# A change to a kernel

A Trainium2 kernel in Tile. Each change is traced through the code before it is run; then its result is given, and at the end why.

## The inputs

From the reference program:

~~~python
D_MODEL = 1024
BATCH = 1
SEQ = 2048
DEPTH = 1
MIX_WIDTH = D_MODEL
SB_WIDTH = D_MODEL // 2
SB_HEADS = 8
SB_HEAD_DIM = SB_WIDTH // SB_HEADS
POOL_WIDTH = MIX_WIDTH - SB_WIDTH
POOL_WINDOWS = (2, 4, 8, 16)
POOL_GROUPS = len(POOL_WINDOWS)
POOL_GROUP_DIM = POOL_WIDTH // POOL_GROUPS
IN_WIDTH = 3 * SB_WIDTH + POOL_WIDTH
D_FF = -(-8 * D_MODEL // (3 * 256)) * 256
Q_BLOCK = 128
N_MOD = 6
EPS = 1e-6
kernel_name = "hybrid_stickbreak_pool_block"
_drawn_inputs = setup_inputs
def setup_inputs(seed: int = 0) -> dict:
    key = jax.random.key(seed)
    ks = jax.random.split(key, 16)
    f32 = jnp.float32
    def nrm(k, shape, fan_in):
        return jax.random.normal(k, shape, f32) * fan_in ** -0.5
    def gain(k):
        return 1.0 + 0.05 * jax.random.normal(k, (DEPTH, D_MODEL), f32)
    return {
        "x": jax.random.normal(ks[0], (BATCH, SEQ, D_MODEL), f32),
        "c": jax.random.normal(ks[1], (BATCH, D_MODEL), f32),
        "w_cond": nrm(ks[2], (DEPTH, D_MODEL, N_MOD * D_MODEL), D_MODEL),
        "b_cond": 0.01 * jax.random.normal(ks[3], (DEPTH, N_MOD * D_MODEL), f32),
        "g_mix_pre": gain(ks[4]),
        "g_mix_post": gain(ks[5]),
        "w_in": nrm(ks[6], (DEPTH, D_MODEL, IN_WIDTH), D_MODEL),
        "w_pool": nrm(ks[7], (DEPTH, POOL_GROUPS, POOL_GROUP_DIM, POOL_GROUP_DIM), POOL_GROUP_DIM),
        "pool_scale": 1.0 + 0.1 * jax.random.normal(ks[8], (DEPTH, POOL_WIDTH), f32),
        "w_out": nrm(ks[9], (DEPTH, MIX_WIDTH, D_MODEL), MIX_WIDTH),
        "g_ffn_pre": gain(ks[10]),
        "g_ffn_post": gain(ks[11]),
        "w_gate": nrm(ks[12], (DEPTH, D_MODEL, D_FF), D_MODEL),
        "w_up": nrm(ks[13], (DEPTH, D_MODEL, D_FF), D_MODEL),
        "w_down": nrm(ks[14], (DEPTH, D_FF, D_MODEL), D_FF),
    }
def setup_inputs(seed=0):
    import zlib
    import numpy as np
    out = dict(_drawn_inputs(seed))
    spreads = {}
    factors = {'b_cond': 3.724}
    for name, (base, spread) in spreads.items():
        noise = np.random.default_rng([zlib.crc32(name.encode()), seed]).standard_normal(out[name].shape)
        drawn = base * np.exp(spread * noise) if base else spread * noise
        out[name] = __import__('jax').numpy.asarray(drawn.astype(out[name].dtype))
    for name, factor in factors.items():
        out[name] = (out[name] * factor).astype(out[name].dtype)
    return out
~~~

## The kernel

This version passes the check below. Parts that the changes do not touch are left out, as marked.

~~~python
import itertools
from contextlib import ExitStack
import concourse.bass as bass
import concourse.tile as tile
from concourse import mybir
from concourse.masks import make_identity
from concourse._compat import with_exitstack
F32 = mybir.dt.float32
F32R = mybir.dt.float32r
AF = mybir.ActivationFunctionType
ALU = mybir.AluOpType
ET = mybir.EngineType
PSUM = bass.MemoryType.PSUM
DRAM = bass.MemoryType.DRAM
P = 128
S = 2048
D = 1024
KC = D // P
HK = KC // 2
HEADS = 8
DH = 64
SBW = 512
NG = 4
DFF = 2816
NF = DFF // P
TB = 512
NTB = S // TB
NT = S // P
EPS = 1e-6
NEG = -1e30
LAG = 2
OFF = 7
ZB, WB = 3, 2
FT = {"sr": 4, "p1": 1, "u2": 2, "u3": 2, "u4": 1, "cu": 2, "s": 6, "gs": 3, "tr": 4, "gf": 1}
PAIRS, HELD = 6, 4
RB = PAIRS - 1
LOAD_AT = (-20, -8)
SPLIT_AT = ((-14, -11, -8, -5), (-8, -6, -4, -2))
@with_exitstack
def block_kernel(ctx, tc, x, c, w_cond, b_cond, g_mix_pre, g_mix_post, w_in, w_pool,
# ... lines 41 to 43 left out
    of = out[0]
# ... lines 45 to 47 left out
    def raw(ap):
        return ap.bitcast(F32)
    def split(hi, lo, src, low=nc.vector):
        nc.scalar.copy(hi, src)
        low.tensor_tensor(lo, src, raw(hi), ALU.subtract)
    def rows(w):
        return w.rearrange("(kc p) n -> p kc n", p=P)
    def mm3(ps, terms, first=True, last=True):
        n = len(terms)
        for i, ((lh, ll), (rh, rl)) in enumerate(terms):
            nc.tensor.matmul(ps, lh, rh, start=first and i == 0, stop=False)
            nc.tensor.matmul(ps, lh, rl, start=False, stop=False)
            nc.tensor.matmul(ps, ll, rh, start=False, stop=last and i == n - 1)
    def open_pool(stack, name, bufs=1, side=None):
        kw = {"side": side} if side else {}
        return stack.enter_context(tc.tile_pool(name=name, bufs=bufs, reuse_waits="tile", **kw))
    dram = ctx.enter_context(tc.tile_pool(name="dram", bufs=1, space=DRAM))
    const = ctx.enter_context(tc.tile_pool(name="const", bufs=1))
    def dt(name, shape):
        return dram.tile(shape, F32, tag=name, name=name)
# ... lines 68 to 81 left out
    ident = const.tile([P, P], F32, tag="ident", name="ident")
    make_identity(nc, ident)
    mhalf = const.tile([P, 1], F32, tag="mhalf", name="mhalf")
    nc.vector.memset(mhalf, -0.5)
    mods = {n: const.tile([P, KC], F32, tag=n, name=n) for n in ("am", "bm", "af", "bf")}
    fx = None
    def ft(tag, name, shape=(P, TB)):
        return fx.tile(list(shape), F32, tag=tag, bufs=FT[tag], name=name)
    def rstd_of(pool, ss, name):
        v = pool.tile([P, 1], F32, tag="rs_v", bufs=2, name=f"{name}_v")
        nc.vector.tensor_scalar(v, ss, 1.0 / D, EPS, ALU.mult, ALU.add)
        r = pool.tile([P, 1], F32, tag="rs_r", bufs=4, name=f"{name}_r")
        nc.gpsimd.tensor_tensor(r, v, mhalf, ALU.pow)
        return r
    def modulated_t(pool, new_ps, xs, a, b, name):
        for half in range(2):
# ... lines 98 to 101 left out
            h32 = ft("tr", f"{name}_h{half}", (P, 4, P)) if pool is fx else pool.tile([P, 4, P], F32, tag="h32", bufs=4, name=f"{name}_h{half}")
            for j in range(4):
                kc = 4 * half + j
                if half:
                    nc.scalar.activation(h32[:, j, :], pt[:, j * P:(j + 1) * P], AF.Identity,
                                         bias=b[:, kc:kc + 1], scale=a[:, kc:kc + 1])
                else:
                    nc.vector.tensor_scalar(h32[:, j, :], pt[:, j * P:(j + 1) * P],
                                            a[:, kc:kc + 1], b[:, kc:kc + 1], ALU.mult, ALU.add)
            yield slice(4 * half, 4 * half + 4), h32
    ph1 = ExitStack()
    order = ExitStack()
    order.enter_context(tc.manual_schedule(engines={ET.PE, ET.Activation, ET.DVE, ET.Pool}))
    psp = ctx.enter_context(tc.tile_pool(name="ps1", bufs=2, space=PSUM, reuse_waits="tile"))
    c1 = open_pool(ph1, "c1")
    wst = open_pool(ph1, "wst", bufs=2)
    up = open_pool(ph1, "up")
    def psum(tag, bufs, name):
        return psp.tile([P, TB], F32, tag=tag, bufs=bufs, name=name)
    turn = [0]
    def mm_ps(name, alone=False):
        turn[0] += 1
        return z_ps(name) if turn[0] % 2 and not alone else psum("mm", 1, name)
    z_ps = lambda name: psum("z", ZB, name)
    t_ps = lambda name: psum("wt", WB, name)
    av_ps = lambda name: psum("av", 2, name)
    ident_r = c1.tile([P, P], F32R, tag="ident_r", name="ident_r")
    nc.vector.tensor_copy(ident_r, ident)
    ones = c1.tile([P, P], F32, tag="ones", name="ones")
    nc.vector.memset(ones, 1.0)
    one = ones[:, 0:1]
    ones_r = c1.tile([P, P], F32R, tag="ones_r", name="ones_r")
    nc.vector.tensor_copy(ones_r, ones)
    neg32 = c1.tile([P, P], F32, tag="neg32", name="neg32")
# ... lines 136 to 138 left out
    neg_r = c1.tile([P, P], F32R, tag="neg_r", name="neg_r")
    nc.vector.tensor_copy(neg_r, neg32)
    rcnt = c1.tile([P, 16], F32, tag="rcnt", name="rcnt")
    for j in range(16):
        nc.gpsimd.memset(rcnt[:, j:j + 1], 1.0 / (j + 1))
    colv = c1.tile([P, 68], F32, tag="colv", name="colv")
    cs = c1.tile([P, KC], F32, tag="cs", name="cs")
    halo = [c1.tile([P, 16], F32, tag=f"halo{g}", name=f"halo{g}") for g in range(NG)]
# ... lines 147 to 151 left out
    hc = open_pool(pro, "hc", side="right")
    tokp = open_pool(pro, "tok", bufs=2, side="right")
    condst = ExitStack()
    cond = open_pool(condst, "cond", bufs=2, side="right")
    ht = {}
    lows = []
    c_sb = cond.tile([P, KC], F32, tag="c", bufs=1, name="c_sb")
    nc.sync.dma_start(c_sb, c[0].rearrange("(p kc) -> p kc", p=P))
    vrows = cond.tile([P, P], F32, tag="vrows", bufs=1, name="vrows")
# ... lines 161 to 163 left out
    nc.sync.dma_start(vrows[64:68, :], pool_scale[0].rearrange("(r q) -> r q", q=P))
    nc.scalar.activation(cs, c_sb, AF.Sigmoid)
    nc.vector.tensor_tensor(cs, cs, c_sb, ALU.mult)
    tv = t_ps("tv")
    nc.tensor.transpose(tv[:, 0:68], vrows[0:68, :], ident[0:68, 0:68])
    nc.vector.tensor_copy(colv, tv[:, 0:68])
    wc_rows = w_cond.rearrange("(p kc) n -> p kc n", p=P)
    def cond_load(part, kc, wc):
        nc.sync.dma_start(wc, wc_rows[:, kc, part * D:(part + 1) * D])
        return wc
    def cond_step(acc, kc, wc):
        if kc == 0:
            nc.vector.tensor_scalar_mul(acc, wc, cs[:, 0:1])
        else:
            nc.vector.scalar_tensor_tensor(acc, wc, cs[:, kc:kc + 1], acc, ALU.mult, ALU.add)
    def new_wc(name):
        return cond.tile([P, D], F32, tag="wc", bufs=4, name=name)
    def new_acc(part):
        return cond.tile([P, D], F32, tag="acc", bufs=2, name=f"acc{part}")
    def column_part(acc, part, dst):
        ps = t_ps(f"cp{part}")
        for kc in range(KC):
            nc.tensor.matmul(ps[:, kc:kc + 1], acc[:, kc * P:(kc + 1) * P], ones[:, 0:1],
                             start=True, stop=True)
        nc.vector.tensor_tensor(dst, ps[:, 0:KC], colv[:, part * KC:(part + 1) * KC], ALU.add)
    def plus_one_times(dst, g0):
        nc.vector.scalar_tensor_tensor(dst, dst, 1.0, colv[:, g0:g0 + KC], ALU.add, ALU.mult)
    def gate_part(acc, part, g_post, dst):
        hi, lo = (tokp.tile([P, D], F32R, tag=tag, name=f"gs{part}{tag}") for tag in ("xt", "xs"))
# ... lines 193 to 195 left out
        for _ in range(4):
            yield
        for half in range(2):
            cols = slice(half * TB, (half + 1) * TB)
            ps = z_ps(f"gp{part}_{half}")
            nc.tensor.matmul(ps, ones_r, hi[:, cols], start=True, stop=False)
            nc.tensor.matmul(ps, ones_r, lo[:, cols], start=False, stop=True)
            nc.vector.tensor_tensor(g[:, cols], g[:, cols], ps, ALU.mult)
        nc.sync.dma_start(dst, g)
    last_sum = {}
    def cond_sums(part, acc):
        if part in (2, 5):
            b = cond.tile([1, D], F32, tag="brow", bufs=1, name=f"br{part}")
            nc.sync.dma_start(b, b_cond[0:1, part * D:(part + 1) * D])
        for kc in range(KC):
# ... lines 211 to 213 left out
            else:
                nc.scalar.mul(wc, wc, cs[:, kc:kc + 1])
                other = wc if kc == 6 else other
                if kc == 7:
                    nc.gpsimd.tensor_tensor(wc, wc, other, ALU.add)
                    last_sum[part] = wc
            if kc == 0 and part in (2, 5):
                nc.vector.tensor_tensor(acc[0:1, :], acc[0:1, :], b, ALU.add)
            yield
    def cond_end(part, acc):
        yield
        yield
        nc.vector.tensor_tensor(acc, acc, last_sum.pop(part), ALU.add)
        for _ in range(1 if part in (2, 5) else 4):
            yield
        if part in (2, 5):
            yield from gate_part(acc, part, *((g_mix_post, gmd) if part == 2 else (g_ffn_post, gfd)))
        else:
            column_part(acc, part, mods["bf" if part == 3 else "af"])
            if part == 4:
                plus_one_times(mods["af"], 56)
    def rest_of_cond():
        end = iter(())
        for part in (2, 3, 4, 5):
            acc = new_acc(part)
            for _ in cond_sums(part, acc):
                next(end, None)
                yield
            for _ in end:
                pass
            end = cond_end(part, acc)
        for _ in end:
            yield
    def normed_rows(tb, j, xs=None):
        t0 = tb * TB + j * P
        xt = tokp.tile([P, D], F32, tag="xt", name=f"xt{tb}_{j}")
        ss = tokp.tile([P, 1], F32, tag="ss", name=f"ss{tb}_{j}")
        if xs is None:
            xs = tokp.tile([P, D], F32, tag="xs", name=f"xs{tb}_{j}")
# ... lines 253 to 262 left out
    def tokens(tb, k, cols=slice(0, TB)):
        if tb == 1:
            both = ht[1][k // HK]
            return both[:, 0, k % HK, cols], both[:, 1, k % HK, cols]
        return ht[tb][0][:, k, cols], ht[tb][1][:, k, cols]
    def new_tokens(tb):
        pool = {0: ha, 2: hb, 3: ha}[tb]
        ht[tb] = (pool.tile([P, KC, TB], F32R, tag="hi", name=f"hth{tb}"),
                  pool.tile([P, KC, TB], F32R, tag="lo", name=f"htl{tb}"))
    def put_tokens(tb, j, xs):
        hi, lo = ht[tb]
# ... lines 274 to 276 left out
            def low(h=hi[:, kcs, cols], l=lo[:, kcs, cols], src=h32, eng=eng):
                nc.scalar.copy(h, src)
                eng.tensor_tensor(l, src, raw(h), ALU.subtract)
# ... lines 280 to 285 left out
    def token_ops(tb):
        new_tokens(tb)
        xs = normed_rows(tb, 0)
        yield
        for j in range(4):
            nxt = normed_rows(tb, j + 1) if j < 3 else None
            yield from put_tokens(tb, j, xs)
            xs = nxt
    def store_qk(tb, ps, dst, name):
        pool, tag, bufs = (tokp, "e", 2) if tb < 2 else (wst, "e", 1)
        both = pool.tile([P, 2, TB], F32R, tag=tag, bufs=bufs, name=f"{name}_{tb}")
        split(both[:, 0], both[:, 1], ps)
        nc.sync.dma_start(dst[tb].rearrange("l p t -> p l t"), raw(both))
    def pool_ops(tb, ps, g):
        win = 2 << g
        u = up.tile([P, 16 + TB], F32, tag="u", name=f"u{g}_{tb}")
        m = None
        if tb > 1:
            m = up.tile([P, TB], F32, tag="um", name=f"um{g}_{tb}")
        def take():
            if m is None:
                nc.scalar.copy(u[:, 16:], ps)
            else:
                nc.scalar.mul(u[:, 16:], ps, 1.0 / win)
                nc.scalar.copy(m, ps)
            if tb == 2:
                nc.scalar.mul(u[:, 0:16], halo[g], 1.0 / win)
            else:
                nc.gpsimd.tensor_copy(u[:, 0:16], halo[g])
            nc.gpsimd.tensor_copy(halo[g], u[:, TB:TB + 16])
        yield take
        prev, step, ahead, n = u, 1, 1, 0
        while step < win:
            cur = up.tile([P, 16 + TB], F32, tag=f"us{n % 2}", name=f"us{g}_{tb}_{step}")
# ... lines 320 to 322 left out
        if m is None:
            m = up.tile([P, TB], F32, tag="um", name=f"um{g}_{tb}")
        def mean():
            if tb > 1:
                nc.gpsimd.tensor_tensor(m, prev[:, 16:], m, ALU.subtract)
                nc.sync.dma_start(mtd[tb][4 + g], m)
                return
            nc.vector.scalar_tensor_tensor(m, prev[:, 16:], 1.0 / win, u[:, 16:], ALU.mult, ALU.subtract)
            if tb == 0:
                first = up.tile([P, 16], F32, tag="uf", name=f"uf{g}")
                nc.vector.tensor_tensor(first[:, 0:win], prev[:, 16:16 + win], rcnt[:, 0:win], ALU.mult)
                nc.vector.tensor_tensor(m[:, 0:win], first[:, 0:win], u[:, 16:16 + win], ALU.subtract)
            nc.sync.dma_start(mtd[tb][4 + g], m)
# ... lines 336 to 338 left out
    def run_small():
        if urgent:
            urgent.pop(0)()
        elif small:
            op = next(small[0], None)
            if op is None:
                small.pop(0)
                run_small()
            else:
                op()
    base = {"q": 0, "k": SBW, "u": 3 * SBW}
    def chunk_load(chunk, th, pair=None):
        kind, m = chunk
        nm = f"w{kind}{m}_{th}"
        w32 = wst.tile([P, KC, P], F32, tag="w32", name=f"{nm}_32")
        n0 = base[kind] + m * P
        nc.sync.dma_start(w32, rows(w_in)[:, :, n0:n0 + P])
        return (w32, *(pair or (wsp.tile([P, KC, P], F32R, tag="wh", name=f"{nm}_h"),
                                wsp.tile([P, KC, P], F32R, tag="wl", name=f"{nm}_l"))))
    def chunk_split(c, part):
        ks = slice(2 * part, 2 * part + 2)
        split(c[1][:, ks, :], c[2][:, ks, :], c[0][:, ks, :], nc.gpsimd)
# ... lines 361 to 368 left out
        for at in sorted(at for at in todo if at < 0):
            for n, part in todo[at]:
                loaded[n] = chunk_load(chunks[n], th)
        for i, (n, tb) in enumerate(tasks):
# ... lines 373 to 392 left out
    def take_chunk(chunk, tb, ps):
        kind, m = chunk
        if kind == "u":
            ops = pool_ops(tb, ps, m)
            urgent.append(next(ops))
            small.append(ops)
        else:
            urgent.append(lambda: store_qk(tb, ps, (qd if kind == "q" else kd)[m], f"{kind}{m}"))
    def v_pieces(wvs, pool):
        for tb in (1, 0, 2, 3):
            for j in range(4):
                ps = mm_ps(f"v{tb}_{j}")
                cols = slice(j * P, (j + 1) * P)
                for k in range(KC):
                    mm3(ps, [(tokens(tb, k, cols), (wvs[0][:, k, :], wvs[1][:, k, :]))],
                        first=k == 0, last=k == KC - 1)
                    if k == KC - 1:
                        urgent.append(lambda a=(tb, j, ps, pool): store_v(*a))
                    run_small()
                    yield
    def store_v(tb, j, ps, pool):
        ve = tokp.tile([P, HEADS, 2, DH], F32R, tag="e", bufs=2, name=f"ve{tb}_{j}")
        split(ve[:, :, 0, :], ve[:, :, 1, :], ps.rearrange("p (h d) -> p h d", d=DH))
        nc.sync.dma_start(vd[tb][j * P:(j + 1) * P], raw(ve.rearrange("p h l d -> p h (l d)")))
    def drain_small():
        while small or urgent:
            run_small()
    def weave(main, sides):
        done = [0] * len(sides)
        for n, _ in enumerate(main):
            for i, (ops, first, every) in enumerate(sides):
                if n >= first + done[i] * every:
                    done[i] += 1
                    next(ops, None)
        for ops, _, _ in sides:
            for _ in ops:
                pass
    chunks = [("q", 0), ("k", 0), ("q", 1), ("u", 0), ("k", 1), ("u", 1), ("q", 2), ("u", 2), ("k", 2),
              ("u", 3), ("q", 3), ("k", 3)]
    early = [hb.tile([P, 4, D], F32, tag=tag, name=f"early_{tag}") for tag in ("hi", "lo")]
# ... lines 433 to 435 left out
    turned = hc.tile([P, KC, TB], F32, tag="hi", name="turned")
    wcs = hc.tile([P, 4, 2, TB], F32, tag="lo", name="wcs")
    loaded = []
    def row_load(tb, j):
        t0 = tb * TB + j * P
        nc.sync.dma_start(early[tb][:, j, :], xf[t0:t0 + P, :])
        return early[tb][:, j, :]
# ... lines 443 to 445 left out
    acc0 = new_acc(0)
    sums = z_ps("am")
    row = cond.tile([1, TB], F32, tag="brow", bufs=1, name="am_row")
    acc1 = cond.tile([P, 2, TB], F32, tag="acc", bufs=2, name="acc1")
    halves = [slice(half * TB, (half + 1) * TB) for half in range(2)]
    def turn_rows(j):
        for half in range(2):
            pt = t_ps(f"x0_{j}_pt{half}")
            for k in range(4):
                nc.tensor.transpose(pt[:, k * P:(k + 1) * P], ready[j][:, (4 * half + k) * P:(4 * half + k + 1) * P], ident)
            dst = turned[:, 4 * half:4 * half + 4, j * P:(j + 1) * P]
            src = pt.rearrange("p (k t) -> p k t", t=P)
            if half:
                nc.scalar.copy(dst, src)
            else:
                nc.vector.tensor_copy(dst, src)
    def sums_load(half, pair):
        two = wcs[:, pair]
        nc.sync.dma_start(two, wc_rows[:, 2 * pair:2 * pair + 2, halves[half]])
        wc = cond.tile([P, 2, TB], F32, tag="wc", bufs=4, name=f"wc1_{half}_{pair}")
        nc.sync.dma_start(wc, wc_rows[:, 2 * pair:2 * pair + 2, D + half * TB:D + (half + 1) * TB])
        return two, wc
    def sums_step(half, pair, two, wc):
        for kk in range(2):
            kc = 2 * pair + kk
            cond_step(acc0[:, halves[half]], kc, two[:, kk])
            if not half:
                nc.tensor.matmul(sums[0:1, :], cs[:, kc:kc + 1], wc[:, kk], start=kc == 0, stop=kc == KC - 1)
            elif not kk:
                cond_step(acc1[:, 0], kc, wc[:, kk])
            else:
                nc.scalar.mul(wc[:, kk] if pair else acc1[:, 1], wc[:, kk], cs[:, kc:kc + 1])
                if pair:
                    nc.gpsimd.tensor_tensor(acc1[:, 1], acc1[:, 1], wc[:, kk], ALU.add)
    def sums_end(half):
        ks = slice(4 * half, 4 * half + 4)
        if not half:
            nc.scalar.copy(row, sums[0:1, :])
        else:
            nc.vector.tensor_tensor(acc1[:, 0], acc1[:, 0], acc1[:, 1], ALU.add)
        ps = t_ps(f"am_columns{half}")
        for kc in range(4 * half, 4 * half + 4):
            nc.tensor.matmul(ps[:, KC + kc:KC + kc + 1], acc0[:, kc * P:(kc + 1) * P], ones[:, 0:1], start=True, stop=True)
# ... lines 489 to 496 left out
        nc.vector.tensor_tensor(am, ps[:, ks], colv[:, KC + 4 * half:KC + 4 * half + 4], ALU.add)
        nc.vector.scalar_tensor_tensor(am, am, 1.0, colv[:, 48 + 4 * half:52 + 4 * half], ALU.add, ALU.mult)
    def modulate(tb, kc, src):
        hi, lo = tokens(tb, kc)
        a, b = mods["am"][:, kc:kc + 1], mods["bm"][:, kc:kc + 1]
        h32 = tokp.tile([P, TB], F32, tag="h32", bufs=4, name=f"h{tb}_{kc}")
        nc.scalar.activation(hi, src, AF.Identity, bias=b, scale=a)
        nc.vector.tensor_scalar(h32, src, a, b, ALU.mult, ALU.add)
        (nc.gpsimd, nc.vector)[kc % 2].tensor_tensor(lo, h32, raw(hi), ALU.subtract)
    def modulate0(*ks):
        for kc in ks:
            modulate(0, kc, turned[:, kc, :])
    def turn1(kc):
        pt = t_ps(f"x1_{kc}")
        for j in range(4):
            nc.tensor.transpose(pt[:, j * P:(j + 1) * P], early1[j][:, kc * P:(kc + 1) * P], ident)
        modulate(1, kc, pt)
    first_ps = {}
    first_banks = {(0, 0): ("mm", 1), (0, 1): ("av", 2), (1, 1): ("av", 2)}
    def first_products(n, tb, *ks):
        if (n, tb) not in first_ps:
            first_ps[n, tb] = psum(*first_banks.get((n, tb), ("z", ZB)), f"first{n}_{tb}")
        ps = first_ps[n, tb]
        for k in ks:
            mm3(ps, [((loaded[n][1][:, k, :], loaded[n][2][:, k, :]), tokens(tb, k))], first=k == 0, last=k == KC - 1)
        if ks[-1] == KC - 1:
            take_chunk(chunks[n], tb, ps)
    coming = [sums_load(0, pair) for pair in range(4)]
# ... lines 525 to 530 left out
    loaded.append(chunk_load(chunks[2], 0, [tokp.tile([P, KC, P], F32R, tag="xs", name=f"third{n}") for n in "hl"]))
    coming += [sums_load(1, pair) for pair in range(2, 4)]
    ht[1] = [hb.tile([P, 2, HK, TB], F32R, tag="hi", name="ht1a")]
# ... lines 534 to 548 left out
    chunk_split(loaded[1], 3)
    for scale in scales:
        scale()
    sums_step(1, 0, *coming[0])
    first_products(1, 0, 2, 3)
# ... lines 554 to 574 left out
    ht[1].append(hc.tile([P, 2, HK, TB], F32R, tag="lo", name="ht1b"))
    loaded.append(chunk_load(chunks[3], 0, [tokp.tile([P, KC, P], F32R, tag="xt", name=f"fourth{n}") for n in "hl"]))
# ... lines 577 to 582 left out
    spare = hc.tile([P, 4, D], F32, tag="hi", name="spare")
    rest = rest_of_cond()
    for n in range(3):
        for ks in ((4, 5), (6, 7)):
            first_products(n, 1, *ks)
            run_small()
            next(rest)
            if n < 2:
                chunk_split(loaded[3], 2 * n + ks[0] // 6)
    tasks = [(n, tb) for n in range(3, len(chunks)) for tb in range(2)]
    wvs = []
    def v_weight_ops():
        condst.close()
        pool = open_pool(pro, "wv", bufs=2, side="right")
        wvs.extend((pool, pool.tile([P, KC, SBW], F32R, tag="wvh", bufs=1, name="wvh"),
                    pool.tile([P, KC, SBW], F32R, tag="wvl", bufs=1, name="wvl")))
# ... lines 599 to 610 left out
    def pool_map_ops():
# ... lines 612 to 615 left out
        for g in range(NG):
            wp.append([pool.tile([P, P], F32R, tag=f"wp{n}{g}", bufs=1, name=f"wp{n}{g}") for n in "hl"])
            pt = t_ps(f"wpt{g}")
            nc.tensor.transpose(pt[:, 0:P], p32[:, g], ident)
            nc.vector.tensor_scalar_mul(p32[:, g], pt[:, 0:P], colv[:, 64 + g:65 + g])
# ... lines 621 to 623 left out
    def out_weight_ops():
        w32 = hc.tile([P, KC, TB], F32, tag="hi", name="wo32")
        parts = hc.tile([P, 2, 4, TB], F32R, tag="lo", name="wo_parts")
        jobs = [(k, half) for k in (4, 5, 6, 7, 0, 1, 2, 3) for half in range(2)]
        def load(i):
            k, half = jobs[i]
            nc.sync.dma_start(w32[:, i % KC], w_out[k * P:(k + 1) * P, half * TB:(half + 1) * TB])
        def store(i):
            k, half = jobs[i]
            for l in range(2):
                nc.sync.dma_start(wod[k][l][:, half * TB:(half + 1) * TB], raw(parts[:, l, i % 4]))
        for i in range(4):
            load(i)
        for _ in range(4):
            yield
        pss = {}
        for i in range(len(jobs) + 1):
# ... lines 641 to 647 left out
            if i in pss:
                split(parts[:, 0, (i - 2) % 4], parts[:, 1, (i - 2) % 4], pss[i])
                store(i - 2)
                yield
            if i and jobs[i - 1][0] >= 4:
                pss[i + 1] = av_ps(f"wf{i}")
                mm3(pss[i + 1], [(wp[jobs[i - 1][0] - 4], (parts[:, 0, (i - 1) % 4], parts[:, 1, (i - 1) % 4]))])
                yield
    wp = []
    first_filler = chunk_load(("q", 0), 1)
    def first_filler_ops():
        for part in range(4):
            chunk_split(first_filler, part)
            yield
    weave(v_pieces(wvs[1:], wvs[0]), [(token_ops(2), 30, 3), (token_ops(3), 62, 3), (pool_map_ops(), 2, 2), (out_weight_ops(), 34, 2), (first_filler_ops(), 20, 4)])
    drain_small()
    pro.close()
    att = open_pool(ph1, "att", bufs=2)
    qkp = open_pool(ph1, "qk", bufs=2)
    kv = {}
    def block_loads(h, tb):
        hp, j = h // 2, h % 2
        r = slice(j * DH, (j + 1) * DH)
        kt = qkp.tile([P, TB], F32R, tag="kt", bufs=6, name=f"kt{h}_{tb}")
        vt = att.tile([P, 4, P], F32R, tag="vt", bufs=6, name=f"vt{h}_{tb}")
        kv[h, tb] = kt, vt
        qt = qkp.tile([P, 2, TB], F32R, tag="qt", name=f"qt{h}_{tb}")
        for l in range(2):
            half = slice(l * DH, (l + 1) * DH)
            nc.sync.dma_start(raw(qt[half]), qd[hp][tb][:, r, :].rearrange("l d t -> d l t"))
            nc.sync.dma_start(raw(kt[half]), kd[hp][tb][l, r, :])
        nc.sync.dma_start(raw(vt), vd[tb][:, h, :].rearrange("(b p) e -> p b e", p=P))
        return qt
    qts, prevs, avs, wss = {}, {}, {}, {}
    scans = []
    def weights_step(u, i):
        h, tb, sc = u
        diag = sc == tb
        kt, qt = kv[h, sc][0], qts[h, tb]
        L = (i + 1) * P if diag else TB
        nm = f"{h}_{tb}_{sc}_{i}"
        z = z_ps(f"z{nm}")
        keys = kt[:, 0:L]
        nc.tensor.matmul(z[:, 0:L], qt[:, 0, i * P:(i + 1) * P], keys, start=True, stop=False)
        nc.tensor.matmul(z[:, 0:L], qt[:, 1, i * P:(i + 1) * P], keys, start=False, stop=not diag)
        if diag:
            nc.tensor.matmul(z[:, i * P:L], ident_r, neg_r, start=False, stop=True)
        sg = att.tile([P, TB], F32, tag="sg", bufs=5, name=f"sg{nm}")
        nc.scalar.activation(sg[:, 0:L], z[:, 0:L], AF.Sigmoid, scale=0.125)
        nc.scalar.activation(z[:, 0:L], z[:, 0:L], AF.Sigmoid, scale=-0.125)
        scans.append((u, i, z, sg, L, nm))
    def scan_step(u, i, z, sg, L, nm):
        diag = u[1] == u[2]
        pr = att.tile([P, TB + 1], F32, tag="pr", bufs=6, name=f"pr{nm}")
        if diag:
            nc.gpsimd.memset(pr[:, L:L + 1], 1.0)
        else:
            nc.gpsimd.tensor_copy(pr[:, L:L + 1], prevs[i][:, 0:1])
        nc.vector.tensor_tensor_scan(pr[:, 0:L][:, ::-1], z[:, 0:L][:, ::-1], sg[:, 0:L],
                                     one if diag else prevs[i][:, 0:1], ALU.mult, ALU.bypass)
        w = att.tile([P, TB], F32, tag="w", bufs=OFF + 4, name=f"w{nm}")
        nc.gpsimd.tensor_tensor(w[:, 0:L], sg[:, 0:L], pr[:, 1:L + 1], ALU.mult)
        prevs[i] = pr
        wss.setdefault(u, []).append(w)
    def turn_step(u, b):
        h, tb, sc = u
        i0 = b if sc == tb else 0
        lo0 = i0 * P
        nm = f"{h}_{tb}_{sc}_{b}"
        wt = t_ps(f"wt{nm}")
        for i in range(i0, 4):
            nc.tensor.transpose(wt[:, i * P:(i + 1) * P], wss[u][i][:, b * P:(b + 1) * P], ident)
        wh = att.tile([P, TB], F32R, tag="wth", bufs=4, name=f"wth{nm}")
        wl = att.tile([P, TB], F32R, tag="wtl", bufs=4, name=f"wtl{nm}")
        split(wh[:, lo0:], wl[:, lo0:], wt[:, lo0:])
        return wh, wl, lo0
    def values_step(u, b, wh, wl, lo0):
        h, tb, sc = u
        hp, j = h // 2, h % 2
        first = sc == tb and b == 0
        last = sc == 0 and b == 3
        if first:
            avs[h, tb] = av_ps(f"av{h}_{tb}")
        av = avs[h, tb]
        vb = kv[h, sc][1][:, b, :]
        nc.tensor.matmul(av[:, lo0:], vb, wh[:, lo0:], start=first, stop=False)
        nc.tensor.matmul(av[:, lo0:], vb, wl[:, lo0:], start=False, stop=last)
        if last:
            end = (h, tb) == (HEADS - 1, NTB - 1)
            o1 = (up if end else wsp).tile([P, TB], F32, tag="um" if end else "o1", bufs=1, name=f"o1_{h}_{tb}")
            nc.scalar.copy(o1, av)
            for part, dst in enumerate((mtd, mld)):
                (nc.scalar if end else nc.sync).dma_start(dst[tb][hp, j * DH:(j + 1) * DH, :], o1[part * DH:(part + 1) * DH])
    def unit_loads(u):
        h, tb, sc = u
        if sc == tb:
            qts[h, tb] = block_loads(h, tb)
    chunks = []
    for hp in range(4):
        chunks += [("q", hp), ("k", hp)]
        chunks += [("u", g) for g in {1: (0, 1), 3: (2, 3)}.get(hp, ())]
    def fillers():
        yield from pieces(1, chunks, tasks, [first_filler])
        while small or urgent:
            run_small()
            yield
# ... lines 754 to 756 left out
    N_PIECES = 9 * 2 * len(chunks) + 10
# ... lines 758 to 760 left out
    HB_FREE = N_PIECES - 10 - 18 + 1
    END = 78
    START = 34
    for _ in range(START):
        next(fill)
    taken = START
    attending = True
    steps = [(u, i) for u in units for i in range(4)]
    def wo_load():
        nonlocal wo_next
        for l in range(2):
            nc.sync.dma_start(raw(wo[wo_next][l]), wod[wo_next][l])
        wo_next += 1
    SEQUENCE = [sb * NT // 2 + half * 4 + i for sb in range(2) for i in range(4) for half in range(2)]
    mixed = {}
    banks = itertools.cycle([("z", ZB)] * ZB + [("mm", 1)] + [("wt", WB)] * WB + [("av", 2)] * 2)
    f_ps = lambda name: psum(*next(banks), name)
    def mix_load(T):
        tb, cols = T // 4, slice((T % 4) * P, (T % 4 + 1) * P)
        m32 = (wst if T in SEQUENCE[:2] else op0).tile([P, KC, P], F32, tag="w32", name=f"m32_{T}")
        nc.sync.dma_start(m32, mtd[tb][:, :, cols].rearrange("k p t -> p k t"))
        if T in SEQUENCE[:2]:
            if not l32s:
                both = wst.tile([P, 2, TB], F32R, tag="e", bufs=1, name="l32s")
                l32s.extend(raw(both[:, n]).rearrange("p (k t) -> p k t", k=HK) for n in range(2))
            l32 = l32s.pop(0)
        else:
            l32 = wsp.tile([P, HK, P], F32, tag="o1", bufs=1, name=f"l32_{T}")
        nc.sync.dma_start(l32, mld[tb][:, :, cols].rearrange("k p t -> p k t"))
        return T, m32, l32
    def mix_add(T, m32, l32):
        nc.gpsimd.tensor_tensor(m32[:, 0:HK], m32[:, 0:HK], l32, ALU.add)
        return T, m32
    def mix_split(T, m32):
        mh = wsp.tile([P, KC, P], F32R, tag="wh", name=f"mh_{T}")
        ml = wsp.tile([P, KC, P], F32R, tag="wl", name=f"ml_{T}")
        for half in range(2):
            ks = slice(4 * half, 4 * half + 4)
            split(mh[:, ks], ml[:, ks], m32[:, ks])
        return T, mh, ml
    def mix_products(T, mh, ml):
        pss = []
        for nh in range(2):
            cs2 = slice(nh * TB, (nh + 1) * TB)
            pss.append(f_ps(f"mix{T}_{nh}"))
            for k in range(KC):
                mm3(pss[nh], [((mh[:, k, :], ml[:, k, :]), (wo[k][0][:, cs2], wo[k][1][:, cs2]))],
                    first=k == 0, last=k == KC - 1)
                yield
        mixed[T] = pss
    FIRST_LOADS = (len(steps) - 14, len(steps) - 10)
    FIRST_SPLITS = (len(steps) - 3, len(steps) + 2)
    FIRST_ADDS = (len(steps) - 6, len(steps) - 1)
    PER_STEP = 3
    firsts, products, l32s = [], [], []
    def mix_pieces(count):
        while products and count:
            if next(products[0], 0) == 0:
                products.pop(0)
            else:
                count -= 1
    waiting = []
    spent = 0.0
    for n in range(len(steps) + OFF):
        if n < len(steps):
# ... lines 826 to 829 left out
            spent += 2.5 if u[1] == u[2] else 4.0
        if len(scans) > 1 or n >= len(steps) and scans:
            scan_step(*scans.pop(0))
        if len(waiting) > LAG:
            values_step(*waiting.pop(0))
        if n >= OFF:
            u, b = steps[n - OFF]
            waiting.append((u, b, *turn_step(u, b)))
        goal = START + (N_PIECES - START) * spent / (4 * sum(area[:END]))
        while fill is not None and taken < goal:
            taken += 1
            if next(fill, 0) == 0:
                fill = None
        for pool, here in ((hb, not wo and taken >= HB_FREE), (ha, len(wo) == 4 and fill is None)):
            if here:
                hi, lo = (pool.tile([P, 4, D], F32R, tag=tag, name=f"wo_{pool.name}{tag}")
# ... lines 846 to 851 left out
        if n in FIRST_SPLITS:
            products.append(mix_products(*mix_split(*firsts.pop(0))))
        if n in FIRST_ADDS:
            firsts[0] = mix_add(*firsts[0])
# ... lines 856 to 864 left out
    SBT = S // 2
    NTS = SBT // P
    HF = NF // 2
    used = [0]
    def operand(name):
        used[0] += 1
        pool = fx if fx is not None and used[0] % (RB + 1) == 0 else ring
        return [pool.tile([P, TB], F32R, tag=f"w{n}", bufs=1 if pool is fx else RB, name=f"{name}_{n}") for n in "hl"]
    def new_ops(pool, sb, names):
        return {n: (pool.tile([P, HK, TB], F32R, tag=f"{n}h", bufs=1, name=f"{n}h{sb}"),
                    pool.tile([P, HK, TB], F32R, tag=f"{n}l", bufs=1, name=f"{n}l{sb}")) for n in names}
    EARLY = ("b11", "b21", "t2", "t3")
    LATE = ("t1", "t4", "b22")
    def put(ops, n, cols, src, low=nc.vector):
        split(ops[n][0][:, :, cols], ops[n][1][:, :, cols], src, low)
# ... lines 880 to 884 left out
    gm = op.tile([P, D], F32, tag="gm", bufs=1, name="gm")
    nc.sync.dma_start(gm, gmd)
    def after_mix(T):
        pss = mixed.pop(T)
        xt = op.tile([P, D], F32, tag="xt", name=f"xr{T}")
        nc.sync.dma_start(xt, xf[T * P:(T + 1) * P, :])
        ss = op.tile([P, 2], F32, tag="ss", name=f"mss{T}")
        x1 = op.tile([P, D], F32, tag="x1", name=f"x1_{T}")
# ... lines 893 to 901 left out
        s2 = op.tile([P, 1], F32, tag="s2", name=f"s2_{T}")
# ... lines 903 to 907 left out
    held_rows = {}
    def put_h2(T, xs, pool=None):
        i, second = T % NTS % HK, T % NTS >= HK
        cols = slice(i * P, (i + 1) * P)
# ... lines 912 to 932 left out
    class Step:
        def __init__(self, pairs, split, mm, take=()):
            self.pairs, self.split, self.mm, self.take, self.ahead = pairs, split, mm, list(take), []
    def quarters(w32):
        return [w32[:, i, k:k + HK, :].rearrange("p k n -> p (k n)") for i in (0, 1) for k in (0, HK)]
    def matrix(kind, src, sb, j, take):
# ... lines 939 to 941 left out
        def load():
            pool = ring if kind == "g" else fx
            st["w32"] = w32 = pool.tile([P, 2, KC, P], F32, tag="w32", bufs=1, name=f"{name}_32")
            for i, f in enumerate((j, j + HF)):
                (nc.scalar if turn_back else nc.sync).dma_start(w32[:, i], rows(src)[:, :, f * P:(f + 1) * P])
            st["a11"], st["a12"], st["s1"], st["a22"] = quarters(w32)
        def s3():
            st["s3"] = ft("sr", f"{name}_s3")
            nc.gpsimd.tensor_tensor(st["s3"], st["a11"], st["s1"], ALU.subtract)
        def s1():
            nc.gpsimd.tensor_tensor(st["s1"], st["s1"], st["a22"], ALU.add)
        def s2():
            st["s2"] = ft("sr", f"{name}_s2")
            nc.gpsimd.tensor_tensor(st["s2"], st["s1"], st["a11"], ALU.subtract)
        def s4():
            st["s4"] = ft("sr", f"{name}_s4")
            nc.gpsimd.tensor_tensor(st["s4"], st["a12"], st["s2"], ALU.subtract)
        def plus(tag, ps, rest):
            t = ft("tr" if turn_back else tag, f"{tag}{name}")
            nc.vector.tensor_tensor(t, ps, rest, ALU.add)
            return t
        def take_p1(ps):
            st["p1"] = ft("tr" if turn_back else "cu" if sb == j == 0 and kind == "u" else "p1", f"p1{name}")
            nc.scalar.copy(st["p1"], ps)
        def take_p6(ps):
            st["u2"] = plus("u2", ps, st["p1"])
        def take_p7(ps):
            st["u3"] = plus("u3", ps, st["u2"])
        def take_p5(ps):
            take(1, 1, ps, st["u3"])
            st["u4"] = plus("u4", ps, st["u2"])
        def step(w, t, after):
            def split_w():
                h, l = operand(f"{name}_{w}")
                split(h, l, st[w])
                st[w + "r"] = [x.rearrange("p (k n) -> p k n", k=HK) for x in (h, l)]
            def mm():
                st["ps"] = ps = f_ps(f"{t}_{name}")
                (wh, wl), (th, tl) = st[w + "r"], ops[t]
                mm3(ps, [((wh[:, k, :], wl[:, k, :]), (th[:, k, :], tl[:, k, :])) for k in range(HK)])
                return ps
# ... lines 983 to 998 left out
        def take_gate(i, tb, ps, rest):
            s = ss[i, tb] = ft("s", f"s{sb}_{j}_{i}{tb}")
            nc.vector.tensor_tensor(s, ps, rest, ALU.add)
            nc.scalar.activation(s, s, AF.Silu)
        def keep(n, s):
            nc.sync.dma_start(ga[sb][n][:, j, :], s)
# ... lines 1005 to 1029 left out
    def combine(eng, b11, b12, b21, b22):
        for n, t, x, y, op in (("t3", b12, b22, b12, ALU.subtract), ("t2", b11, b12, b11, ALU.add),
                               ("t1", b22, b22, b11, ALU.subtract), ("t4", b21, b21, b11, ALU.subtract)):
            eng.tensor_tensor(t, x, y, op)
            yield n, t
    def down_sums(j):
        st = []
        def load():
            for i, n0 in ((j, 0), (j, TB), (j + HF, 0), (j + HF, TB)):
                st.append(ft("tr", f"wd{i}_{n0}"))
                nc.sync.dma_start(st[-1], w_down[i * P:(i + 1) * P, n0:n0 + TB])
            st.append(combine(nc.gpsimd, *st))
        def one():
            n, t = next(st[4])
            nc.sync.dma_start(td[n][:, j, :], t)
        return [load] + [one] * 4
    def raw_tokens(tags, sb, i):
        r = []
        for n, tag in enumerate(tags):
            t = ft(tag, f"hs{sb}_{i}_{n}", (P, HK, P))
            half, k = n % 2, n // 2 * HK
            nc.sync.dma_start(t, h2d[sb * NTS + half * HK + i][:, k:k + HK, :])
            r.append(t)
        return r
    def late_operands():
        slots = ["tr"] * 4 + ["gs"] * 3 + ["u4"]
        todo = [(n, i) for n in LATE for i in range(HK)]
        raw = []
        def load():
            if len(raw) < len(todo):
                n, i = todo[len(raw)]
                t = ft(slots[len(raw) % len(slots)], f"{n}{i}_raw", (P, HK, P))
                nc.sync.dma_start(t, lated[n][i] if n in lated else h2d[HK + i][:, HK:KC, :])
                raw.append(t)
        for _ in slots:
# ... lines 1065 to 1088 left out
    def down(sb, dn):
        st = {}
        slots = ["s"] * 4 + ["u2", "u2", "u3", "u3"]
        wd_rows = w_down.rearrange("(i j p) n -> i p j n", p=P, i=2)
        quads = []
        def start():
            st["gf"] = gf = ft("gf", f"gf{sb}", (P, D))
            nc.sync.dma_start(gf, gfd)
            st["ss"] = dn().tile([P, NTS, 2], F32, tag="fss", bufs=1, name=f"fss{sb}")
            for n in ("v", "u"):
                st[n] = [ft(slots.pop(0), f"y{sb}_{n}{i}") for i in range(HK)]
        def add_block(ps, i, j, g, w):
            cols = slice(i * P, (i + 1) * P)
            mm3(ps, [((g[0][:, cols], g[1][:, cols]), w)], first=j == 0, last=j == HF - 1)
        def phase(n, a, b, parts, held=0):
# ... lines 1104 to 1108 left out
            QF = 3 if n == "p1" else 4
            def chunk(j):
                name = f"{sb}{n}_{j}"
                def load_g():
                    m = min(QF, HF - j)
                    t = (ring, fx)[len(quads) % 2].tile([P, 4, TB], F32, tag="w32", bufs=1, name=f"g{name}")
                    quads.append(t)
                    ph["gq", j // QF] = t
                    nc.sync.dma_start(t[:, 0:m], ga[sb][a][:, j:j + m, :])
                def load_w():
                    ph["w", j] = t = ft("tr", f"w{name}")
                    nc.sync.dma_start(t, src[:, j, :])
                def split_gw():
                    pairs = []
                    for kind, s in (("g", ph["gq", j // QF][:, j % QF, :]), ("w", ph["w", j])):
                        if j >= HF - held:
                            pair = [dn().tile([P, TB], F32R, tag=f"{kind}k{l}", bufs=held, name=f"{kind}{name}{l}") for l in "hl"]
                        else:
                            pair = operand(f"{kind}{name}")
                        split(*pair, s)
                        pairs.append(pair)
                    ph[j] = pairs
                def mm():
                    if j == 0:
                        ph["ps"] = [f_ps(f"dn{sb}{n}_{i}") for i in range(HK)]
                    for i in range(HK):
                        add_block(ph["ps"][i], i, j, *ph[j])
# ... lines 1136 to 1147 left out
            if held:
                def tail(i):
                    def mm():
                        for j in range(HF - held, HF):
                            add_block(ph["ps"][i], i, j, *ph[j])
                    after = [(i, f) for f in parts[:2]] + ([(i - 1, parts[3])] if i else []) + [(i, parts[2])]
                    after += [(i, parts[3])] * (i == HK - 1)
                    return Step(0, lambda: None, mm, [(1, lambda i=i, f=f: f(i, ph["ps"][i])) for i, f in after])
                r += [tail(i) for i in range(HK)]
            return r
        def add(t, ps, rest):
            nc.vector.tensor_tensor(t, ps, rest, ALU.add)
        def half_done(t, row, half, junk, eng=nc.gpsimd):
            nc.scalar.activation(junk, t, AF.Square, accum_out=st["ss"][:, row, half:half + 1])
            eng.tensor_tensor(t, t, st["gf"][:, half * TB:(half + 1) * TB], ALU.mult)
        def row_tile(tag, kind, row):
            if not sb:
                return ft(tag, f"{kind}{sb}_{row}{tag}")
            return dn().tile([P, TB], F32, tag=f"{kind}{tag}", bufs=NTS, name=f"{kind}{sb}_{row}{tag}")
        def fetch(row):
            st["x1", row] = [row_tile(tag, "x1b", row) for tag in ("cu", "s")]
            for half, t in enumerate(st["x1", row]):
                nc.sync.dma_start(t, x1d[sb * NTS + row][:, half * TB:(half + 1) * TB])
            if not sb:
                st["c", row] = c = ft("gs", f"cr{row}")
                nc.sync.dma_start(c, f0d[row])
        def norm(row):
            r = st["ss"][:, row, 0:1]
            nc.vector.tensor_tensor(r, r, st["ss"][:, row, 1:2], ALU.add)
            nc.vector.tensor_scalar(r, r, 1.0 / D, EPS, ALU.mult, ALU.add)
            nc.gpsimd.tensor_tensor(r, r, mhalf, ALU.pow)
        def finish(row, c):
            r = st["ss"][:, row, 0:1]
            T = sb * NTS + row
            x1 = st["x1", row]
            for half in (1, 0):
                if half or sb and row == HK - 1:
                    nc.vector.scalar_tensor_tensor(c[half], c[half], r, x1[half], ALU.mult, ALU.add)
                else:
                    nc.scalar.mul(c[half], c[half], r)
                    nc.gpsimd.tensor_tensor(c[half], c[half], x1[half], ALU.add)
                nc.sync.dma_start(of[T * P:(T + 1) * P, half * TB:(half + 1) * TB], c[half])
        def first_half(row, ps, rest):
            c = st["c", row] = row_tile("gs", "c", row)
            add(c, ps, rest)
        def first_half_done(row, ps):
            c = st["c", row]
            half_done(c, row, int(row >= HK), ps)
            if not sb:
                nc.sync.dma_start(f0d[row], c)
        def p1(i, ps):
            nc.scalar.copy(st["u"][i], ps)
            if sb:
                fetch(HK + i)
        def p2(i, ps):
            first_half(i, ps, st["u"][i])
            if sb:
                fetch(i)
        def p6(i, ps):
            add(st["u"][i], ps, st["u"][i])
        def p7(i, ps):
            add(st["v"][i], ps, st["u"][i])
        def p5(i, ps):
            first_half(HK + i, ps, st["v"][i])
        def p5_done(i, ps):
            first_half_done(HK + i, ps)
            if not sb and i == HK - 1:
                fetch(HK)
                fetch(HK + 1)
        def p4(i, ps):
            add(st["v"][i], ps, st["v"][i])
        def p4_end(i, ps):
            finish(HK + i, (st["v"][i], st["c", HK + i]))
            if not sb:
                fetch((HK + i + 2) % NTS)
        def p3_done(i, ps):
            half_done(st["u"][i], i, 1, ps, nc.vector if sb and i == HK - 1 else nc.gpsimd)
        def p3_end(i, ps):
            finish(i, (st["c", i], st["u"][i]))
            if not sb and i + 2 < HK:
                fetch(i + 2)
# ... lines 1229 to 1243 left out
        def switch():
            nonlocal ops, h2st
            h2st.close()
            h2st = ExitStack()
            ops = new_ops(open_pool(h2st, "ops1"), 1, EARLY + LATE)
        def last():
            h2st.close()
            pools[1] = open_pool(dnst, "dn1")
# ... lines 1252 to 1267 left out
    def split_up_to(n):
        nonlocal split_to
        while split_to < len(steps) and sum(s.pairs for s in steps[n:split_to + 1]) <= PAIRS:
            steps[split_to].split()
            split_to += 1
# ... lines 1273 to 1319 left out
_INS = ["x", "c", "w_cond", "b_cond", "g_mix_pre", "g_mix_post", "w_in", "w_pool", "pool_scale",
        "w_out", "g_ffn_pre", "g_ffn_post", "w_gate", "w_up", "w_down"]
_OUT = ((1, S, D), "float32")
def kernel(**inputs):
# ... lines 1324 to 1328 left out
    for name in _INS:
        a = _np.ascontiguousarray(inputs[name])
        arrays[f"in_{name}_dram"] = a
        args.append(nc.dram_tensor(f"in_{name}_dram", a.shape, mybir.dt.from_np(a.dtype), kind="ExternalInput").ap())
    o = nc.dram_tensor("out_0_dram", _OUT[0], F32, kind="ExternalOutput").ap()
# ... lines 1334 to 1338 left out
~~~

## The check

Each version is built for the chip and then run in the instruction-level simulator with its race detector on. The run must end, and the outputs must be finite and agree with the reference within bounds. A version can fail by a data race, a semaphore race, a deadlock, NaN or inf, wrong values, a read of memory that it has not written, or a refusal by the build. The simulator fills memory that was never written with NaN and refuses most reads of bytes that still belong to an earlier tile. Tile gives a tile its slot at its first write; tiles of one tag take their slots in the order in which the code first writes them, while other ready work may be reordered; a deadlock over slots is found when the kernel is built.

## Change 1, to the kernel above

~~~diff
--- before.py
+++ after.py
@@ -30,7 +30,7 @@
 NEG = -1e30
 LAG = 2
 OFF = 7
-ZB, WB = 3, 2
+PRB = 6
 FT = {"sr": 4, "p1": 1, "u2": 2, "u3": 2, "u4": 1, "cu": 2, "s": 6, "gs": 3, "tr": 4, "gf": 1}
 PAIRS, HELD = 6, 4
 RB = PAIRS - 1
@@ -121,10 +121,11 @@
     turn = [0]
     def mm_ps(name, alone=False):
         turn[0] += 1
-        return z_ps(name) if turn[0] % 2 and not alone else psum("mm", 1, name)
-    z_ps = lambda name: psum("z", ZB, name)
-    t_ps = lambda name: psum("wt", WB, name)
-    av_ps = lambda name: psum("av", 2, name)
+        return z_ps(name) if turn[0] % 2 and not alone else mm_only(name)
+    def bank_cycle(*tags):
+        tags = itertools.cycle(tags)
+        return lambda name: psum(next(tags), 1, name)
+    z_ps, t_ps, av_ps, mm_only = bank_cycle("z0", "z1", "z2"), bank_cycle("w0", "w1"), bank_cycle("a0", "a1"), bank_cycle("mm")
     ident_r = c1.tile([P, P], F32R, tag="ident_r", name="ident_r")
     nc.vector.tensor_copy(ident_r, ident)
     ones = c1.tile([P, P], F32, tag="ones", name="ones")
@@ -512,10 +513,10 @@
             nc.tensor.transpose(pt[:, j * P:(j + 1) * P], early1[j][:, kc * P:(kc + 1) * P], ident)
         modulate(1, kc, pt)
     first_ps = {}
-    first_banks = {(0, 0): ("mm", 1), (0, 1): ("av", 2), (1, 1): ("av", 2)}
+    first_banks = {(0, 0): mm_only, (0, 1): av_ps, (1, 1): av_ps}
     def first_products(n, tb, *ks):
         if (n, tb) not in first_ps:
-            first_ps[n, tb] = psum(*first_banks.get((n, tb), ("z", ZB)), f"first{n}_{tb}")
+            first_ps[n, tb] = first_banks.get((n, tb), z_ps)(f"first{n}_{tb}")
         ps = first_ps[n, tb]
         for k in ks:
             mm3(ps, [((loaded[n][1][:, k, :], loaded[n][2][:, k, :]), tokens(tb, k))], first=k == 0, last=k == KC - 1)
@@ -678,7 +679,7 @@
             nc.sync.dma_start(raw(kt[half]), kd[hp][tb][l, r, :])
         nc.sync.dma_start(raw(vt), vd[tb][:, h, :].rearrange("(b p) e -> p b e", p=P))
         return qt
-    qts, prevs, avs, wss = {}, {}, {}, {}
+    qts, carries, avs, wss = {}, {}, {}, {}
     scans = []
     def weights_step(u, i):
         h, tb, sc = u
@@ -694,20 +695,23 @@
             nc.tensor.matmul(z[:, i * P:L], ident_r, neg_r, start=False, stop=True)
         sg = att.tile([P, TB], F32, tag="sg", bufs=5, name=f"sg{nm}")
         nc.scalar.activation(sg[:, 0:L], z[:, 0:L], AF.Sigmoid, scale=0.125)
-        nc.scalar.activation(z[:, 0:L], z[:, 0:L], AF.Sigmoid, scale=-0.125)
-        scans.append((u, i, z, sg, L, nm))
-    def scan_step(u, i, z, sg, L, nm):
+        pr = att.tile([P, TB + 1], F32, tag="pr", bufs=PRB, name=f"pr{nm}")
+        nc.scalar.activation(pr[:, 0:L], z[:, 0:L], AF.Sigmoid, scale=-0.125)
+        scans.append((u, i, pr, sg, L, nm))
+    def scan_step(u, i, pr, sg, L, nm):
         diag = u[1] == u[2]
-        pr = att.tile([P, TB + 1], F32, tag="pr", bufs=6, name=f"pr{nm}")
-        if diag:
+        carry = carries.pop(i, None)
+        if carry is None:
             nc.gpsimd.memset(pr[:, L:L + 1], 1.0)
         else:
-            nc.gpsimd.tensor_copy(pr[:, L:L + 1], prevs[i][:, 0:1])
-        nc.vector.tensor_tensor_scan(pr[:, 0:L][:, ::-1], z[:, 0:L][:, ::-1], sg[:, 0:L],
-                                     one if diag else prevs[i][:, 0:1], ALU.mult, ALU.bypass)
+            nc.gpsimd.tensor_copy(pr[:, L:L + 1], carry)
+        nc.vector.tensor_tensor_scan(pr[:, 0:L][:, ::-1], pr[:, 0:L][:, ::-1], sg[:, 0:L],
+                                     one if carry is None else carry, ALU.mult, ALU.bypass)
+        if u[2]:
+            carries[i] = att.tile([P, 1], F32, tag=f"carry{i}", bufs=2, name=f"carry{nm}")
+            nc.gpsimd.tensor_copy(carries[i], pr[:, 0:1])
         w = att.tile([P, TB], F32, tag="w", bufs=OFF + 4, name=f"w{nm}")
         nc.gpsimd.tensor_tensor(w[:, 0:L], sg[:, 0:L], pr[:, 1:L + 1], ALU.mult)
-        prevs[i] = pr
         wss.setdefault(u, []).append(w)
     def turn_step(u, b):
         h, tb, sc = u
@@ -765,6 +769,7 @@
         next(fill)
     taken = START
     attending = True
+    z_ps, t_ps, av_ps, mm_only = bank_cycle(*('z0', 'z1')), bank_cycle(*('w0', 'w1', 'z2')), bank_cycle(*('a0', 'a1')), bank_cycle(*('mm',))
     steps = [(u, i) for u in units for i in range(4)]
     def wo_load():
         nonlocal wo_next
@@ -773,8 +778,7 @@
         wo_next += 1
     SEQUENCE = [sb * NT // 2 + half * 4 + i for sb in range(2) for i in range(4) for half in range(2)]
     mixed = {}
-    banks = itertools.cycle([("z", ZB)] * ZB + [("mm", 1)] + [("wt", WB)] * WB + [("av", 2)] * 2)
-    f_ps = lambda name: psum(*next(banks), name)
+    f_ps = bank_cycle("z0", "z1", "z2", "mm", "w0", "w1", "a0", "a1")
     def mix_load(T):
         tb, cols = T // 4, slice((T % 4) * P, (T % 4 + 1) * P)
         m32 = (wst if T in SEQUENCE[:2] else op0).tile([P, KC, P], F32, tag="w32", name=f"m32_{T}")
~~~

### Trace

1. The diff, hunk by hunk.
 - Constants: `ZB, WB` go and `PRB = 6` comes.
 - PSUM helpers: tags z(3), wt(2), av(2), mm(1) become eight one-buffer tags z0, z1, z2, w0, w1, a0, a1, mm, picked by cycles.
 - `first_banks` now holds functions.
 - `prevs` becomes `carries`.
 - `weights_step`: `pr` is allocated here and receives the second sigmoid.
 - `scan_step`: the scan runs in place in `pr`. A [P,1] `carry{i}` (bufs 2) replaces the previous `pr`.
 - Before the attention loop the cycles are rebound: z over z0, z1; t over w0, w1, z2.
 - `f_ps`: one cycle over all eight tags.

2. PSUM size. A [P,512] fp32 tile takes 2 KiB, one bank. Before: 3+1+2+2 = 8 banks. After: 8 tags of one bank each, also 8, with `bufs` passed as 1 in each call. The whole of PSUM is used and no more.

3. Names. `mm_ps` calls `z_ps` and `mm_only`, both assigned in the enclosing function before any call. The rebinding happens in that same function, so closures such as `weights_step` see the new cycles. `bank_cycle` rebinds its own parameter, and each lambda keeps its own iterator. No printed line still uses `ZB`, `WB` or `prevs`.

4. A one-buffer tag has a strict rule under the manual order of PE, Activation, DVE and Pool: no access to the old tile may stand behind the first write of the next tile on that tag in the same engine's order, or wait, directly or through its own engine's order, for that write or for work behind it. The old z tag could take any of three free slots, so each overlapping lifetime needs a check.

5. Prologue z lifetimes. `sums` takes z0 and is read last by `nc.scalar.copy(row, sums[0:1, :])`. The z users of `first_products` are (1,0), (2,0) and (2,1). In creation order they take z1, z2, z0, so only the third reuses z0. The old pool also had three slots and needed `sums` finished there. `gate_part` uses two z tiles, each written and read at once, beside at most one open piece: open z_k, then z_{k+1} and z_{k+2}, and the next piece returns to z_k after its close. Evacuation is queued by `urgent.append` and popped by the `run_small` that follows in `v_pieces`. `pieces` is partly left out.

6. Prologue w and a lifetimes. `turn_rows` copies each `pt` before the next but one. `column_part` reads its tile immediately. The a banks take (0,1) and (1,1), later `wf` tiles: `split(... pss[i])` precedes `pss[i + 1] = av_ps(...)`. All backward.

7. Is a filler open on z0 or z1 when attention begins? There are 9 pieces per task, by `N_PIECES = 9 * 2 * len(chunks) + 10`. START = 34 gives three full tasks (27) and 7 pieces of the fourth. Earlier `mm_ps` calls number 18 tasks plus 16 v tiles = 34 if `pieces` calls it once per task. The fillers are then turns 35 (z), 36 (mm), 37 (z), 38 (mm). The open one sits on mm, so z0, z1 and z2 are closed. Later fillers must be `alone` on mm, as the flag `attending` suggests; those lines are left out.

8. Attention steady state. In `weights_step`, z is written by PE and read by two ACT sigmoids, then never again, since `scans.append` now carries `pr`. Step 0 uses z0, step 1 z1, step 2 z0, whose readers stand two steps earlier. `turn_step` number k uses w0, w1, z2 by k mod 3, each evacuated by `split` in the same call. For av, (h,tb) opens at its diagonal and closes at `sc == 0, b == 3`, in sequence, so a0 and a1 alternate cleanly.

9. The tail, where `f_ps` takes z0 and z1 for the first mix tile and z2 and mm for the second, all held until `after_mix`. Units: 8 heads x (1+2+3+4) = 80, so 320 steps. `weights_step` last runs at n = 319. Turn k runs at n = k+7: k = 317 (317 mod 3 = 2) takes z2 at n = 324, k = 318 takes w0, k = 319 takes w1 at n = 326.

10. Could the mix hold z0 before n = 319? The split is queued at n = 317. Were pieces taken at once, z0 would be held while steps 318 and 319 write z0 and z1, a cycle on PE. The call of `mix_pieces` is left out. The printed stage distances point elsewhere: adds at -6 and -1, splits at -3 and +2, the adds 3 ahead of the splits; the same spacing again would put products at 0 and +5. With PER_STEP = 3 and start n = 320, 16 pieces end in n = 325, where piece 17 first writes z2. The last z2 turn was at 324. Under that start the banks just fit; a start two steps earlier would not. The start itself is not printed, so this stays the open risk.

11. `pr` lifetimes. It is allocated in `weights_step`, written by ACT, scanned one step later and last read by the `w` product and the carry copy. At most two or three are live against 6 slots. The old code held four as `prevs`. Column L is written by Pool only and columns 0..L-1 by ACT then DVE, so both operands of the product (`sg[:, 0:L]` and `pr[:, 1:L + 1]`) are written.

12. In-place scan. Input and output are the same reversed pattern, element by element, so each element is read before its own write. The partial-overlap hazard the Trainium skill gives for VectorE belongs to the 2-port modes of single-source operations; here there are two SBUF tensor inputs. Both start at partition 0, one quadrant, which also avoids its hang condition. The [P,1] scalar starts there too.

13. Carry values. Diagonal sc = tb: `pop` gives None, and column L = 1.0 with initial `one`. If sc > 0, `carries[i]` gets `pr[:, 0:1]`, the full product. At sc = 0 nothing is stored, so the next head's diagonal sees None. Example tb = 3: 3 stores, 2 pops and stores, 1 likewise, 0 pops only. tb = 0: never stored. Two buffers per i cover the old carry read beside the new one. The copy stands after the DVE scan, and Tile makes the cross-engine wait. Off-diagonal L is 512, and `pr` has 513 columns. The order of `units` is left out, but `prevs[i]` had the same key and needed the same sequence.

14. Space. The carries add eight 4-byte columns before padding and `pr` keeps 6 buffers, so growth is small. The SBUF total cannot be formed.

15. Weighing. Arithmetic, operands and bank counts hold. The riskiest new access is the held mix tile on z0, z1 and then z2 against the last `z_ps` and `t_ps` calls. It is closed only if products start at the end of the steps, as `FIRST_SPLITS` and `FIRST_ADDS` suggest with their spacing of 3. If the hidden call starts earlier, a slot deadlock would be met first. The forecast is a pass.

Verdict before the run: it passes the check (chance of passing: 73 in 100).

### Result

The version passed the check. It also gave the right result on a Trainium2 chip.

## Why change 1 passed

A near version deadlocked:

~~~text
DeadlockException: Deadlock detected!
Tile first2_1_660 (needed by I-661, InstMatmult from kernel.py::59) is waiting for a slot of tag 'z' of pool 'ps1' (bufs=2); all of that tag's slots are held by first1_0_502, first2_0_560.
Tile wc2_4_825 (needed by I-826, InstDMACopy from kernel.py::173) is waiting for a slot of tag 'wc' of pool 'cond' (bufs=4); all of that tag's slots are held by wc2_0_772, wc2_1_788, wc2_2_799, wc2_3_814.
Tile wu1_0_32_918 (needed by I-919, InstDMACopy from kernel.py::356) is waiting for a slot of tag 'w32' of pool 'wst' (bufs=2); all of that tag's slots are held by wk1_0_32_841, wu0_0_32_676.
[cut]
~~~

From that version to this one:

~~~diff
--- before.py
+++ after.py
@@ -32,5 +32,4 @@
 OFF = 7
 PRB = 6
-ZB, WB = 2, 3
 FT = {"sr": 4, "p1": 1, "u2": 2, "u3": 2, "u4": 1, "cu": 2, "s": 6, "gs": 3, "tr": 4, "gf": 1}
 PAIRS, HELD = 6, 4
@@ -123,8 +122,9 @@
     def mm_ps(name, alone=False):
         turn[0] += 1
-        return z_ps(name) if turn[0] % 2 and not alone else psum("mm", 1, name)
-    z_ps = lambda name: psum("z", ZB, name)
-    t_ps = lambda name: psum("wt", WB, name)
-    av_ps = lambda name: psum("av", 2, name)
+        return z_ps(name) if turn[0] % 2 and not alone else mm_only(name)
+    def bank_cycle(*tags):
+        tags = itertools.cycle(tags)
+        return lambda name: psum(next(tags), 1, name)
+    z_ps, t_ps, av_ps, mm_only = bank_cycle("z0", "z1", "z2"), bank_cycle("w0", "w1"), bank_cycle("a0", "a1"), bank_cycle("mm")
     ident_r = c1.tile([P, P], F32R, tag="ident_r", name="ident_r")
     nc.vector.tensor_copy(ident_r, ident)
@@ -514,8 +514,8 @@
         modulate(1, kc, pt)
     first_ps = {}
-    first_banks = {(0, 0): ("mm", 1), (0, 1): ("av", 2), (1, 1): ("av", 2)}
+    first_banks = {(0, 0): mm_only, (0, 1): av_ps, (1, 1): av_ps}
     def first_products(n, tb, *ks):
         if (n, tb) not in first_ps:
-            first_ps[n, tb] = psum(*first_banks.get((n, tb), ("z", ZB)), f"first{n}_{tb}")
+            first_ps[n, tb] = first_banks.get((n, tb), z_ps)(f"first{n}_{tb}")
         ps = first_ps[n, tb]
         for k in ks:
@@ -770,4 +770,5 @@
     taken = START
     attending = True
+    z_ps, t_ps, av_ps, mm_only = bank_cycle(*('z0', 'z1')), bank_cycle(*('w0', 'w1', 'z2')), bank_cycle(*('a0', 'a1')), bank_cycle(*('mm',))
     steps = [(u, i) for u in units for i in range(4)]
     def wo_load():
@@ -778,6 +779,5 @@
     SEQUENCE = [sb * NT // 2 + half * 4 + i for sb in range(2) for i in range(4) for half in range(2)]
     mixed = {}
-    banks = itertools.cycle([("z", ZB)] * ZB + [("mm", 1)] + [("wt", WB)] * WB + [("av", 2)] * 2)
-    f_ps = lambda name: psum(*next(banks), name)
+    f_ps = bank_cycle("z0", "z1", "z2", "mm", "w0", "w1", "a0", "a1")
     def mix_load(T):
         tb, cols = T // 4, slice((T % 4) * P, (T % 4 + 1) * P)
~~~

The easiest place to break is the prologue's demand for z banks. `sums` takes the first one. Chunk 1 for tb 0 and chunk 2 for tb 0 and tb 1 then take one each, through `first_banks.get((n, tb), z_ps)`. These last three tiles must be open together. `bank_cycle("z0", "z1", "z2")` gives them z1, z2 and z0, and z0 is free once `nc.scalar.copy(row, sums[0:1, :])` has read `sums`.

The near version set `ZB, WB = 2, 3` for the whole kernel. Its message shows `first2_1_660` waiting for tag 'z' with bufs=2, both slots held by `first1_0_502` and `first2_0_560`. The waits on `wc` and `w32` likely follow from that one.

The passing version uses the two-z, three-w split only from the rebinding after `attending = True`. There `weights_step` needs a z bank only until its two sigmoids, and z2 serves `turn_step`. The rule, that a tile waits until a slot of its tag is released and that a cycle of such waits stops the build, comes from the message and the stated check. The total stays at eight 2 KiB banks, the PSUM size the Trainium skill gives.

The trace in hindsight. Step 5 decided it: with `sums` on z0, the three first-product tiles take z1, z2 and z0, exactly the three tiles that the near version could not hold in two slots. Steps 8 and 9 recount correctly: 80 units, 320 steps, and turn 317 on z2 at n = 324. Step 10 rests on a guess, since the `mix_pieces` call is left out. The pass shows that its real start causes no slot cycle, though not that it is n = 320. Step 7 leans on the left-out `pieces` for one `mm_ps` call per task and for `alone`. Step 13 leans on the unseen order of `units`. The pass on simulator and chip also settles the in-place scan and the SBUF total for this kernel.

To carry over. When PSUM banks are moved between tags for one phase of a manually scheduled kernel, count the tiles open at once under each tag in every phase, the prologue included, and check that the new split begins only after the phase that needs the old one.
